# A change to a kernel

A Trainium2 kernel in raw Bass. Each change is traced through the code before it is run; then its result is given, and at the end why.

## The inputs

From the reference program:

~~~python
D_MODEL = 1024
BATCH = 1
SEQ = 2048
DEPTH = 1
CHUNK = 64
N_META = 16
HEAD_DIM = 64
A_HEADS = 8
A_KV_HEADS = 2
A_WINDOW = 128
A_WINDOW_CHUNKS = A_WINDOW // CHUNK
B_HEADS = 8
B_KV_RANK = 128
IDX_HEADS = 8
IDX_DIM = 64
TOPK_MAX = 256
B_Q_BLOCK = 64
D_FF = -(-8 * D_MODEL // (3 * 256)) * 256
DEEPNORM_ALPHA = (2 * DEPTH) ** 0.25
DEEPNORM_BETA = (8 * DEPTH) ** -0.25
A_Q = A_HEADS * HEAD_DIM
A_KV = A_KV_HEADS * HEAD_DIM
B_Q = B_HEADS * HEAD_DIM
IN_COLS = (A_Q, A_KV, A_KV, B_Q, B_KV_RANK, IDX_HEADS * IDX_DIM, IDX_DIM, IDX_HEADS, 2 * D_MODEL)
IN_WIDTH = sum(IN_COLS)
kernel_name = "hybrid_swa_sink_dsa_gated_deepnorm"
_drawn_inputs = setup_inputs
def setup_inputs(seed: int = 0) -> dict:
    key = jax.random.key(seed)
    ks = jax.random.split(key, 24)
    def nrm(k, shape, scale):
        return jax.random.normal(k, shape, jnp.float32) * scale
    beta = DEEPNORM_BETA
    return {
        "x": nrm(ks[0], (BATCH, SEQ, D_MODEL), 1.0),
        "meta_tokens": nrm(ks[1], (N_META, D_MODEL), 1.0),
        "ln0_g": 1.0 + nrm(ks[2], (D_MODEL,), 0.02),
        "ln0_b": nrm(ks[3], (D_MODEL,), 0.02),
        "w_in": nrm(ks[4], (DEPTH, D_MODEL, IN_WIDTH), D_MODEL ** -0.5),
        "b_gate": nrm(ks[5], (DEPTH, 2 * D_MODEL), 0.02),
        "kv_norm_g": 1.0 + nrm(ks[6], (DEPTH, B_KV_RANK), 0.02),
        "w_uk": nrm(ks[7], (DEPTH, B_HEADS, B_KV_RANK, HEAD_DIM), B_KV_RANK ** -0.5),
        "w_uv": nrm(ks[8], (DEPTH, B_HEADS, B_KV_RANK, HEAD_DIM), B_KV_RANK ** -0.5),
        "k_idx_g": 1.0 + nrm(ks[9], (DEPTH, IDX_DIM), 0.02),
        "k_idx_b": nrm(ks[10], (DEPTH, IDX_DIM), 0.02),
        "sinks": nrm(ks[11], (DEPTH, A_HEADS), 0.5),
        "w_o_a": nrm(ks[12], (DEPTH, A_Q, D_MODEL), A_Q ** -0.5 * beta),
        "w_o_b": nrm(ks[13], (DEPTH, B_Q, D_MODEL), B_Q ** -0.5 * beta),
        "w_out": nrm(ks[14], (DEPTH, D_MODEL, D_MODEL), D_MODEL ** -0.5 * beta),
        "ln1_g": 1.0 + nrm(ks[15], (DEPTH, D_MODEL), 0.02),
        "ln1_b": nrm(ks[16], (DEPTH, D_MODEL), 0.02),
        "w_ff_gate": nrm(ks[17], (DEPTH, D_MODEL, D_FF), D_MODEL ** -0.5),
        "w_ff_up": nrm(ks[18], (DEPTH, D_MODEL, D_FF), D_MODEL ** -0.5),
        "w_ff_down": nrm(ks[19], (DEPTH, D_FF, D_MODEL), D_FF ** -0.5 * beta),
        "ln2_g": 1.0 + nrm(ks[20], (DEPTH, D_MODEL), 0.02),
        "ln2_b": nrm(ks[21], (DEPTH, D_MODEL), 0.02),
    }
def setup_inputs(seed=0):
    import zlib
    import numpy as np
    out = dict(_drawn_inputs(seed))
    spreads = {}
    factors = {'meta_tokens': 8.0,
     'b_gate': 8.0,
     'kv_norm_g': 8.0,
     'k_idx_g': 5.134,
     'k_idx_b': 6.364,
     'sinks': 8.0,
     'ln1_g': 2.748,
     'ln1_b': 2.729,
     'ln2_g': 2.953,
     'ln2_b': 2.749}
    for name, (base, spread) in spreads.items():
        noise = np.random.default_rng([zlib.crc32(name.encode()), seed]).standard_normal(out[name].shape)
        drawn = base * np.exp(spread * noise) if base else spread * noise
        out[name] = __import__('jax').numpy.asarray(drawn.astype(out[name].dtype))
    for name, factor in factors.items():
        out[name] = (out[name] * factor).astype(out[name].dtype)
    return out
~~~

## The kernel

This version passes the check below. Parts that the changes do not touch are left out, as marked.

~~~python
from contextlib import ExitStack
import concourse.bass as bass
from concourse import mybir
ALU = mybir.AluOpType
ACT = mybir.ActivationFunctionType
AX = mybir.AxisListType.X
F32 = mybir.dt.float32
F32R = mybir.dt.float32r
I32 = mybir.dt.int32
BF16 = mybir.dt.bfloat16
P = 128
D = 1024
KT = D // P
SEQ = 2048
# ... lines 15 to 17 left out
HEADS = 8
DH = 64
# ... lines 20 to 22 left out
GROUP = 512
# ... lines 24 to 29 left out
START = 1
MARK = -3e38
R_QA, R_KA, R_VA, R_QB, R_CB, R_QI, R_KI, R_WI, R_GATE = 0, 512, 640, 768, 1280, 1408, 1920, 1984, 2048
SPLIT_CHUNKS = 16
GATE_COL = 1992
FIRST_CHUNKS, KEY_CHUNKS = [4, 5, 10, 15, 11, 12, 13, 14], 4
WIN = 2 * CHUNK + CHUNK
WA = META + WIN
TINY, TOP = 2.0 ** -126, 3e38
MANTISSA = 23
EXPONENTS = [64, 32, 16, 8, 4, 2, 1]
ROUNDS = len(EXPONENTS) + 1 + MANTISSA
TILES = SEQ // P
STEPS = TILES * HEADS
# ... lines 44 to 51 stand in the diff
class Scope(ExitStack):
    def __init__(self, nc, tag):
        super().__init__()
        self.nc, self.tag, self.all_sems = nc, tag, []
    def sb(self, name, shape, dt=F32):
        return self.enter_context(self.nc.sbuf_tensor(f"{self.tag}_{name}", shape, dt))
    def ps(self, name, shape):
        return self.enter_context(self.nc.psum_tensor(f"{self.tag}_{name}", shape, F32))
    def sem(self, name):
        self.all_sems.append(self.enter_context(self.nc.semaphore(f"{self.tag}_{name}")))
        return self.all_sems[-1]
    def begin(self, sp):
        for sem in self.all_sems:
            sp.sem_inc(sem, START)
    def sems(self, name, n=2):
        return [self.sem(f"{name}{i}") for i in range(n)]
def matmul3(pe, out, lhs_hi, lhs_lo, rhs_hi, rhs_lo, start, stop):
    pe.matmul(out, lhs_lo, rhs_hi, start=start, stop=False)
    pe.matmul(out, lhs_hi, rhs_hi, start=False, stop=False)
    return pe.matmul(out, lhs_hi, rhs_lo, start=False, stop=stop)
def make_identity(nc, pool, ident, ready):
    pool.memset(ident[:, :], 0.0)
    pool.drain()
    pool.affine_select(out=ident[:, :], in_=ident[:, :], compare_op=ALU.not_equal, fill=1.0, base=0,
                       pattern=[[-1, P]], channel_multiplier=1).then_inc(ready, 1)
def width(t):
    return META + P * (t + 1)
def blocks(t):
    many = -(-width(t) // 1024)
# ... lines 81 to 95 stand in the diff
        index = width(m // HEADS) + 200 if 0 <= m < STEPS else 0
        tally = 2 * width(2 * q + 2) + 600 if q >= 0 and 2 * q + 2 < TILES else 0
# ... lines 98 to 113 stand in the diff
FIRST_OF_LOAD = {k: min(u for u, x in enumerate(UNITS) if x[2] == k) for k in range(len(LOADS))}
LAST_OF_LOAD = {k: max(u for u, x in enumerate(UNITS) if x[2] == k) for k in range(len(LOADS))}
LAST_OF_GROUP = {g: max(u for u, x in enumerate(UNITS) if x[1] == g) for g in range(NG)}
UNIT_STEPS = unit_steps()
def units_in(n):
    return UNIT_STEPS.get(n, [])
def project_and_select(nc, x, meta_tokens, ln0_g, ln0_b, w_in, b_gate, kv_norm_g, k_idx_g, k_idx_b, h0, proj, v_nat, h_kept, c_kept, dist_kept):
    c_nat_kept, c_hi_kept, c_lo_kept = c_kept
    with Scope(nc, "pj") as s:
        h_hi, h_lo = [s.sb(f"h_hi{u}", [P, KT, GROUP], F32R) for u in range(2)], [s.sb(f"h_lo{u}", [P, KT, GROUP], F32R) for u in range(2)]
        ident = s.sb("ident", [P, P])
        half = s.sb("half", [P, 2])
        raw = [s.sb(f"raw{u}", [P, KT, P]) for u in range(2)]
        id_ready = s.sem("id_ready")
# ... lines 128 to 131 left out
        of_search = (s.sem("iota_ready"), s.sem("wi_loaded"), s.sem("wi_ready"), s.sem("widx_ready"), s.sem("qi_loaded"), s.sem("qi_hi"), s.sem("qi_lo"),
                     s.sem("idx_ready"), s.sem("rel_ready"), s.sem("rel_free"), s.sem("idx_done"), s.sems("count_ready"), s.sems("sign_ready"),
                     s.sems("cand_ready"), s.sems("kth_ready"), s.sem("fix_ready"), s.sem("fix_counted"), s.sem("dist_ready"), s.sem("dist_stored"))
# ... lines 135 to 137 left out
        with Scope(nc, "ln") as a:
# ... lines 139 to 176 left out
            with nc.Block() as block:
                @block.sync
                def _(sp):
# ... lines 180 to 207 left out
                    done = 0
                    for i in range(NT):
# ... lines 210 to 218 left out
                        if i >= 2:
                            for _ in sums_behind(i - 2):
                                store_sum(done)
                                done += 1
# ... lines 223 to 226 left out
                    for k in range(done, len(SUMS)):
# ... lines 228 to 234 left out
                def _(pool):
# ... lines 236 to 243 left out
                    def add_shift(i):
                        n = TOKENS[i][1]
                        pool.wait_ge(scaled, i + 1 + START)
                        pool.tensor_tensor(hb[i % 3][0:n, :], hb[i % 3][0:n, :], shift[0:n, :], ALU.add).then_inc(h_ready, 1)
# ... lines 248 to 258 left out
                def _(dve):
                    def statistics(i):
# ... lines 261 to 269 left out
                        dve.tensor_scalar(var_eps[u][0:n, :], mean_var[u][0:n, 1:2], 1e-5, None, ALU.add).then_inc(var_ready, 1)
# ... lines 271 to 288 left out
                def _(pe):
# ... lines 290 to 309 left out
                    done = 0
                    for i in range(NT):
                        turn(i)
                        for _ in sums_behind(i):
                            sums(done)
                            done += 1
                    for k in range(done, len(SUMS)):
                        sums(k)
                @block.scalar
                def _(act):
# ... lines 320 to 322 left out
                    def scale(i):
# ... lines 324 to 326 left out
                        act.activation(hb[i % 3][0:n, :], hb[i % 3][0:n, :], ACT.Copy, scale=rstd[u][0:n, :]).then_inc(scaled, 1)
# ... lines 328 to 342 left out
                    done = 0
                    for i in range(NT):
                        scale(i)
# ... lines 346 to 349 left out
                        if i >= 2:
                            for _ in sums_behind(i - 2):
                                copy_sum(done)
                                done += 1
                    high_part(NT - 1)
                    for k in range(done, len(SUMS)):
                        copy_sum(k)
            done_with = a.all_sems
        with Scope(nc, "se") as a:
            w_hi, w_lo = [a.sb(f"w_hi{u}", [P, KT, P], F32R) for u in range(2)], [a.sb(f"w_lo{u}", [P, KT, P], F32R) for u in range(2)]
            row = [a.sb(f"row{v}", [P, GROUP]) for v in range(3)]
            bias, bias_rows = a.sb("bias", [P, SPLIT_CHUNKS]), a.sb("bias_rows", [SPLIT_CHUNKS, P])
# ... lines 362 to 366 left out
            cn, kn, vn = [a.sb(f"cn{u}", [P, P]) for u in range(2)], [a.sb(f"kn{u}", [P, 2, DH]) for u in range(2)], a.sb("vn", [P, P])
            ch, cl = [a.sb(f"ch{u}", [P, P], F32R) for u in range(2)], [a.sb(f"cl{u}", [P, P], F32R) for u in range(2)]
            query_key = a.sb("query_key", [P, L])
            qi = a.sb("qi", [P, HEADS, P])
            qi_2 = [a.sb(f"qi_2{u}", [P, HEADS, P], F32R) for u in range(2)]
            w_idx = a.sb("w_idx", [P, TILES, HEADS])
            dist = a.sb("dist", [P, L])
            score = [a.sb("score0", [P, 2, L - 2 * P]), a.sb("score1", [P, 2, L])]
            ints = score[1][:, 0, :].bitcast(I32)
            rel = [a.sb(f"rel{u}", [P, WIDEST]) for u in range(RELS)]
            greater, equal = a.sb("greater", [P, L], BF16), a.sb("equal", [P, L], BF16)
            junk_v, junk_s = a.sb("junk_v", [P, L], BF16), a.sb("junk_s", [P, L], BF16)
            wi_all = dist[0:HEADS, 0:SEQ]
            undo = a.sb("undo", [P, 2])
# ... lines 381 to 386 stand in the diff
            acc = [a.ps(f"acc{u}", [P, GROUP]) for u in range(2)]
            nat, back = a.ps("nat", [P, 512]), a.ps("back", [P, 512])
            big_i = [a.ps(f"big_i{u}", [P, 1024]) for u in range(2)]
            (w_loaded, hi_ready, lo_ready, acc_ready, acc_copied, stored, h_loaded, g_loaded, key_loaded, nat_ready, square_ready, var_ready,
             rstd_ready, norm_ready, back_ready, key_hi, key_lo, v_stored, n_stored, c_stored) = of_units
            (iota_ready, wi_loaded, wi_ready, widx_ready, qi_loaded, qi_hi, qi_lo, idx_ready, rel_ready, rel_free, idx_done, count_ready,
             sign_ready, cand_ready, kth_ready, fix_ready, fix_counted, dist_ready, dist_stored) = of_search
            KEY_TILES = [(j, min(P, L - j)) for j in range(0, L, P)]
            NK = len(KEY_TILES)
            def cuts(t):
                many = 1 if width(t) < 400 else max(2, len(blocks(t)))
                size = -(-width(t) // many // META) * META
                return [(a, min(size, width(t) - a)) for a in range(0, width(t), size)]
            idx_at = {item: i for i, item in enumerate((m, b) for m in range(STEPS) for b in range(len(cuts(m // HEADS))))}
            def index_blocks(m):
                return len(cuts(m // HEADS)) if 0 <= m < STEPS else 0
# ... lines 403 to 413 left out
            def one(tile, c):
                return tile[:, c:c + 1]
# ... lines 416 to 421 left out
            with nc.Block() as block:
                @block.sync
                def _(sp):
# ... lines 425 to 450 left out
                    def store_row(u):
                        chunk, g, k = UNITS[u]
# ... lines 453 to 472 left out
                    for n in range(FIRST_STEP, LAST_STEP + 1):
                        m = n + IDX_AHEAD
                        for u in units_in(n):
                            chunk, g, k = UNITS[u]
# ... lines 477 to 493 left out
                    store_row(len(UNITS) - 1)
                    for v in range(3):
                        sp.wait_ge(stored[v], 16 * len(range(v, len(UNITS), 3)) + START)
# ... lines 497 to 502 left out
                def _(pool):
                    pool.iota(ints, pattern=[[-1, L]], base=META, channel_multiplier=1).then_inc(iota_ready, 1)
                    for e in range(MANTISSA):
                        pool.memset(one(powers, e), 2.0 ** -(e + 1))
# ... lines 507 to 515 left out
                    def low_parts(n, quarters):
                        for u in units_in(n):
                            k = UNITS[u][2]
                            if u == LAST_OF_LOAD[k] and k + 2 < len(LOADS):
                                low_part(k + 2, quarters)
# ... lines 521 to 523 left out
                        pool.tensor_tensor(rstd[0:rows, :], var_eps[0:rows, :], half[0:rows, :], ALU.pow).then_inc(rstd_ready, 1)
                    def low_index(t):
                        pool.drain()
                        pool.wait_ge(qi_hi, t + 1 + START)
                        pool.tensor_tensor(qi_2[t % 2][DH:P, :, :], qi[DH:P, :, :], f32(qi_2[t % 2][DH:P, :, :]), ALU.subtract).then_inc(qi_lo, 1)
                        pool.drain()
                    def orient(q, c):
                        w = width(2 * q + c)
                        pool.wait_ge(count_ready[c], (ROUNDS + 1) * (q - 1) + 1 + START)
                        pool.tensor_scalar(one(sign, c), one(count, c), float(2 * TOPK - w if c else TOPK), 2.0, ALU.is_ge, ALU.mult)
                        pool.memset(one(cand, c), -1.0 if c else 1.0)
                        pool.drain()
                        pool.tensor_scalar(one(sign, c), one(sign, c), -1.0, None, ALU.add)
                        pool.drain()
# ... lines 538 to 546 stand in the diff
                            pool.tensor_scalar(one(step, c), one(count, c), one(wanted, c), up - down, ALU.is_ge, ALU.mult)
                            pool.drain()
                            pool.tensor_scalar(one(cand, c), one(step, c), down, one(cand, c), ALU.add, ALU.mult).then_inc(cand_ready[c], 1)
                        elif r == len(EXPONENTS):
                            pool.tensor_scalar(one(step, c), one(count, c), one(wanted, c), 0.5, ALU.is_ge, ALU.mult)
                            pool.drain()
                            pool.tensor_scalar(one(cand, c), one(step, c), 0.5, one(cand, c), ALU.add, ALU.mult)
                            pool.drain()
                            pool.tensor_scalar(one(cand, c), one(cand, c), -TINY if c else TINY, one(cand, c), ALU.is_le if c else ALU.is_ge, ALU.mult)
                            pool.drain()
                            pool.tensor_scalar(steps[:, c, :], powers[:, :], one(cand, c), None, ALU.mult)
# ... lines 558 to 563 stand in the diff
                            pool.drain()
                            if i < MANTISSA - 1:
                                pool.tensor_tensor(one(cand, c), one(base, c), one(step, c), ALU.add).then_inc(cand_ready[c], 1)
                                pool.drain()
                                after = min(i + 2, MANTISSA - 1)
                                pool.tensor_tensor(one(base, c), one(cand, c), steps[:, c, after:after + 1], ALU.subtract)
                            else:
                                pool.tensor_tensor(one(kth, c), one(base, c), one(step, c), ALU.add)
                        pool.drain()
                    def settle_a(q):
                        pool.tensor_scalar(one(undo, 0), one(sign, 0), 1.0, None, ALU.mult)
                        pool.tensor_tensor(one(kth, 0), one(kth, 0), one(sign, 0), ALU.mult)
                        pool.drain()
                        pool.sem_inc(kth_ready[0], 1)
                    def settle_first(q):
                        pool.tensor_scalar(one(undo, 1), one(sign, 1), 1.0, None, ALU.mult)
                        pool.tensor_scalar(one(kth, 1), one(kth, 1), -1.0, None, ALU.mult)
                        pool.drain()
                        pool.tensor_tensor(fix_cand[:, :], one(kth, 1), steps[:, 1, MANTISSA - 1:MANTISSA], ALU.subtract).then_inc(fix_ready, 1)
                        w = width(2 * q + 1)
                        pool.tensor_scalar(one(wanted, 1), one(wanted, 1), 0.5, (w + 1) * 0.5, ALU.mult, ALU.add)
                        pool.drain()
                    def settle_second(q):
                        pool.wait_ge(fix_counted, q + START)
                        pool.tensor_scalar(one(step, 1), fix_count[:, :], one(wanted, 1), steps[:, 1, MANTISSA - 1:MANTISSA], ALU.is_ge, ALU.mult)
                        pool.drain()
                        pool.tensor_tensor(one(kth, 1), one(kth, 1), one(step, 1), ALU.subtract)
                        pool.drain()
                        pool.tensor_tensor(one(kth, 1), one(kth, 1), one(sign, 1), ALU.mult).then_inc(kth_ready[1], 1)
                        pool.drain()
                    def part_a(n, half):
# ... lines 595 to 597 left out
                        elif q:
                            judge(q, 0, r)
                            if r == ROUNDS - 1:
                                settle_a(q)
                    def part_b(n, half):
                        q, r = search_b(n, half)
                        if n >= 0 and n % (2 * HEADS) == 0 and half == 0 and n:
                            settle_second(n // (2 * HEADS))
                        if q and r < 0:
                            orient(q, 1)
                        elif q:
                            judge(q, 1, r)
                            if r == ROUNDS - 1:
                                settle_first(q)
                    low_part(0)
                    low_part(1)
                    low_index(0)
                    for n in range(FIRST_STEP, LAST_STEP + 1):
                        m = n + IDX_AHEAD
                        for u in units_in(n - 1):
# ... lines 618 to 630 stand in the diff
                def _(pe):
                    def turn_keys(j):
                        n = KEY_TILES[j][1]
                        pe.wait_ge(key_loaded, 48 * (j + 1) + START)
                        pe.wait_ge(norm_ready, j + START)
                        pe.wait_ge(square_ready, j + START)
                        pe.transpose(nat[0:n, 0:P], cin[:, 0:n], ident[:, :])
                        pe.transpose(nat[0:n, 2 * P:2 * P + DH], kin[:, 0:n], ident[0:DH, 0:DH])
                        pe.transpose(nat[0:n, P:2 * P], vin[:, 0:n], ident[:, :]).then_inc(nat_ready, 1)
                    def turn_back(j):
                        n = KEY_TILES[j][1]
                        pe.wait_ge(norm_ready, j + 1 + START)
                        pe.wait_ge(key_lo, j + START)
                        pe.transpose(back[:, 0:n], cn[j % 2][0:n, :], ident[0:n, 0:n])
                        pe.transpose(back[:, P:P + n], kn[j % 2][0:n, :, :].rearrange("p a d -> p (a d)"), ident[0:n, 0:n]).then_inc(back_ready, 1)
                    def unit(u):
                        chunk, g, k = UNITS[u]
# ... lines 648 to 676 left out
                    for n in range(FIRST_STEP, LAST_STEP + 1):
                        m = n + IDX_AHEAD + 2
                        for b in range(index_blocks(m)):
                            index(m, b)
                        for u in units_in(n):
# ... lines 682 to 687 left out
                def _(act):
# ... lines 689 to 695 left out
                    def evacuate(u):
                        chunk, g, k = UNITS[u]
                        act.wait_ge(acc_ready, u + 1 + START)
                        if u >= 3:
                            act.wait_ge(stored[u % 3], 16 * (u // 3) + START)
                        if chunk < SPLIT_CHUNKS:
                            act.activation(row[u % 3][:, :], acc[u % 2][:, :], ACT.Copy).then_inc(acc_copied, 1)
                        else:
                            at = chunk - SPLIT_CHUNKS
                            act.activation(row[u % 3][:, :], acc[u % 2][:, :], ACT.Sigmoid, bias=bias[:, at:at + 1]).then_inc(acc_copied, 1)
# ... lines 706 to 724 left out
                    def rectify(m, b):
                        i = idx_at[m, b]
                        wb = cuts(m // HEADS)[b][1]
                        act.wait_ge(idx_ready, i + 1 + START)
                        if i >= RELS:
                            act.wait_ge(rel_free, i - RELS + 1 + START)
                        act.activation(rel[i % RELS][:, 0:wb], big_i[i % 2][:, 0:wb], ACT.Relu).then_inc(rel_ready, 1)
                    def orient(q):
                        t = 2 * q + 1
                        act.wait_ge(idx_done, t + 1 + START)
                        act.wait_ge(fix_ready, q - 1 + START)
                        act.activation(junk_s[:, 0:width(t)], score_of(t), ACT.Sign, accum_out=one(count, 1)).then_inc(count_ready[1], 1)
                    def flip(q):
                        t = 2 * q + 1
                        act.wait_ge(sign_ready[1], q + START)
# ... lines 740 to 747 stand in the diff
                        if q and r < 0:
                            orient(q)
                        elif q:
                            if r == 0:
                                flip(q)
                            tally(q, r)
                    high_part(0)
                    high_part(1)
                    act.wait_ge(wi_ready, 1 + START)
                    act.activation(w_idx[:, :, :], back[:, 0:TILES * HEADS].rearrange("p (t h) -> p t h", h=HEADS), ACT.Copy,
                                   scale=HEADS ** -0.5 * DH ** -0.5)
                    act.activation(bias[:, :], back[:, P:P + SPLIT_CHUNKS], ACT.Copy)
                    act.drain()
                    act.sem_inc(widx_ready, 1)
                    high_index(0)
                    for n in range(FIRST_STEP, LAST_STEP + 1):
                        m = n + IDX_AHEAD
# ... lines 765 to 787 stand in the diff
                        n = KEY_TILES[j][1]
                        dve.wait_ge(square_ready, j + 1 + START)
                        dve.bn_stats(stats[0:n, :], nat[0:n, 2 * P:2 * P + DH])
                        dve.drain()
                        dve.bn_aggr(mean_var[0:n, :], stats[0:n, :])
                        dve.drain()
                        dve.tensor_scalar(var_eps[0:n, 1:2], mean_var[0:n, 1:2], 1e-5, None, ALU.add)
                        dve.tensor_scalar(var_eps[0:n, 0:1], square[0:n, :], 1.0 / P, 1e-6, ALU.mult, ALU.add)
                        dve.drain()
                        dve.sem_inc(var_ready, 1)
                        dve.wait_ge(rstd_ready, j + 1 + START)
                        if j >= 2:
                            dve.wait_ge(n_stored[j % 2], 16 * (j // 2) + START)
                        if j >= 2:
# ... lines 802 to 807 left out
                        dve.tensor_tensor(kn[j % 2][0:n, 0, :], kn[j % 2][0:n, 1, :], kb[0:n, :], ALU.add)
# ... lines 809 to 815 left out
                    def sum_index(m, b):
# ... lines 817 to 823 left out
                        else:
                            dve.scalar_tensor_tensor(out=out, in0=rel[i % RELS][:, 0:wb], scalar=w_idx[:, t, h:h + 1], in1=out,
                                                     op0=ALU.mult, op1=ALU.add).then_inc(rel_free, 1)
# ... lines 827 to 831 left out
                    def orient(q):
                        dve.wait_ge(kth_ready[0], q - 1 + START)
                        dve.tensor_scalar(junk_v[:, 0:width(2 * q)], score_of(2 * q), 0.0, None, ALU.is_ge, ALU.add, accum_out=one(count, 0)).then_inc(count_ready[0], 1)
                    def flip(q):
                        dve.wait_ge(sign_ready[0], q + START)
                        dve.tensor_scalar(score_of(2 * q), score_of(2 * q), one(sign, 0), None, ALU.mult)
                        dve.drain()
                    def tally(q, r):
                        t = 2 * q
                        dve.wait_ge(cand_ready[0], ROUNDS * (q - 1) + r + 1 + START)
                        dve.tensor_scalar(junk_v[:, 0:width(t)], score_of(t), one(cand, 0), None, ALU.is_ge, ALU.add,
                                          accum_out=one(count, 0)).then_inc(count_ready[0], 1)
                    def tally_fix(q):
                        t = 2 * q + 1
                        dve.wait_ge(fix_ready, q + START)
                        dve.tensor_scalar(greater[:, 0:width(t)], score_of(t), fix_cand[:, :], None, ALU.is_ge, ALU.add,
                                          accum_out=fix_count[:, :]).then_inc(fix_counted, 1)
                    def restore(t):
                        c, x = t % 2, score_of(t)
                        dve.wait_ge(kth_ready[c], t // 2 + START)
                        dve.tensor_scalar(x, x, one(undo, c), None, ALU.mult)
                        dve.drain()
                    def mark_above(t):
                        c, w, x = t % 2, width(t), score_of(t)
                        dve.tensor_scalar(greater[:, 0:w], x, one(kth, c), None, ALU.is_gt, ALU.add, accum_out=one(above, c))
                        dve.drain()
                    def mark_equal(t):
                        c, w, x = t % 2, width(t), score_of(t)
                        dve.tensor_scalar(equal[:, 0:w], x, one(kth, c), None, ALU.is_equal)
                        dve.tensor_scalar(one(left, c), one(above, c), -1.0, float(TOPK), ALU.mult, ALU.add)
                        dve.drain()
                    def number_equal(t):
                        c, w, x = t % 2, width(t), score_of(t)
                        dve.tensor_tensor_scan(x, equal[:, 0:w], equal[:, 0:w], 0.0, ALU.add, ALU.max)
                        dve.drain()
                    def choose(t):
                        c, w, x = t % 2, width(t), score_of(t)
                        dve.scalar_tensor_tensor(out=equal[:, 0:w], in0=x, scalar=one(left, c), in1=equal[:, 0:w], op0=ALU.is_le, op1=ALU.mult)
                        dve.drain()
                    def join(t):
                        w = width(t)
                        dve.tensor_tensor(equal[:, 0:w], equal[:, 0:w], greater[:, 0:w], ALU.add)
# ... lines 874 to 880 left out
                    def first_pair():
# ... lines 882 to 889 left out
                        dve.tensor_scalar(one(kth, 1), eights[:, 2, 0:1], -1.0, None, ALU.mult)
# ... lines 891 to 917 left out
                    def distances(t):
# ... lines 919 to 922 left out
                        dve.scalar_tensor_tensor(out=dist[:, 0:w], in0=query_key[:, 0:w], scalar=float(P * t), in1=hidden[:, 0:w], op0=ALU.add, op1=ALU.max)
# ... lines 924 to 928 left out
                    def part_a(n, half):
                        q, r = search_a(n, half)
                        if q and r < 0:
                            orient(q)
                        elif q:
                            if r == 0:
                                flip(q)
                            tally(q, r)
                    dve.wait_ge(iota_ready, 1 + START)
                    dve.tensor_copy(query_key[:, :], ints)
                    dve.drain()
                    dve.wait_ge(widx_ready, 1 + START)
                    dve.wait_ge(g_loaded, 48 + START)
                    for n in range(FIRST_STEP, LAST_STEP + 1):
                        m = n + IDX_AHEAD
# ... lines 944 to 950 stand in the diff
                            if u < NK:
                                normalize(u)
                        t, at = selected(n)
                        if t:
                            select(t, at, 0)
                        for b in range(index_blocks(m))[:1]:
                            sum_index(m, b)
                        part_a(n, 1)
                        for b in range(index_blocks(m))[1:]:
                            sum_index(m, b)
                        if index_blocks(m) and m % HEADS == HEADS - 1:
                            hide(m // HEADS)
                        if t:
# ... lines 964 to 968 left out
def attention(nc, proj, v_nat, w_uk, w_uv, sinks, attn, c_kept, dist_kept):
    c_nat_kept, c_hi_kept, c_lo_kept = c_kept
    with Scope(nc, "at") as s:
# ... lines 972 to 1027 left out
        def log_blocks(n):
            return len(blocks(n // HEADS)) if n < STEPS else 0
        turn_order, log_order = [], [("log", n, b) for n in range(2) for b in range(log_blocks(n))] + [("log", 2, 0)]
        for n in range(STEPS):
            t, h = divmod(n, HEADS)
            turn_order += transposed_in(n)[0] + transposed_in(n)[1]
            if h == 1:
                log_order.append(("window", t, 0))
            log_order += [("log", n + 2, b) for b in range(1, log_blocks(n + 2))[:1]]
            if h == 1:
                log_order.append(("window", t, 1))
            log_order += [("log", n + 2, b) for b in range(2, log_blocks(n + 2))]
            if n + 3 < STEPS:
                log_order.append(("log", n + 3, 0))
        turn_order += [("out", TILES - 1, 0), ("out", TILES - 1, 1)]
        turn_at = {item: divmod(i, 2)[::-1] for i, item in enumerate(turn_order)}
        pt_at = {item: divmod(i, PT)[::-1] for i, item in enumerate(x for x in turn_order if x[0] != "out")}
        log_at = {item: i for i, item in enumerate(log_order)}
        misc_order = [("absorbed", 0, 0), ("absorbed", 0, 1)]
        for t in range(TILES):
            misc_order += [("product_b", t - 1)] * (t > 0) + [("absorbed", t + 1, 0), ("absorbed", t + 1, 1)] * (t + 1 < TILES)
            misc_order.append(("product_a", t))
        misc_order.append(("product_b", TILES - 1))
        misc_at = {item: i for i, item in enumerate(misc_order)}
        def of_parity(tile, n):
            return tile[:, :, :].rearrange("p (j e) q -> p j e q", e=2)[:, :, n, :]
        with nc.Block() as block:
# ... lines 1055 to 1118 left out
            def _(pool):
# ... lines 1120 to 1143 left out
                def divisor_a(t):
                    pool.wait_ge(exp_a, 4 * (t + 1) + START)
                    pool.tensor_tensor(rden_a[:, :], den_a[:, :], sink_e[:, :], ALU.add).then_inc(sink_used, 1)
# ... lines 1147 to 1154 left out
                for n in range(STEPS):
# ... lines 1156 to 1170 left out
            def _(pe):
# ... lines 1172 to 1208 left out
                def transpose(item):
# ... lines 1210 to 1213 left out
                    elif f == 0:
# ... lines 1215 to 1220 left out
                    else:
                        for m, (a, rows) in enumerate(fours(n // HEADS)[f]):
                            last = pe.transpose(turn[u][0:rows, m * P:m * P + P], u_b[n % 3][:, a:a + rows], ident[:, :])
                    last.then_inc(turn_ready[u], 1)
                def weigh(item):
# ... lines 1226 to 1240 left out
                    else:
                        w = width(n // HEADS)
                        for m, (a, rows) in enumerate(fours(n // HEADS)[f]):
# ... lines 1244 to 1267 left out
                for n in range(STEPS):
# ... lines 1269 to 1304 left out
                    if n + 3 < STEPS:
                        logits(n + 3, 0)
                for item in transposed_in(STEPS - 1)[1]:
# ... lines 1308 to 1312 left out
            def _(act):
# ... lines 1314 to 1320 left out
                def latent_exp(n):
# ... lines 1322 to 1324 left out
                    act.activation(u_b[n % 3][:, 0:width(t)], u_b[n % 3][:, 0:width(t)], ACT.Exp, bias=min_b[:, c, len(blocks(t)) - 1:len(blocks(t))],
                                   scale=-1.0, accum_out=den_b[:, c:c + 1]).then_inc(p_ready, 1)
                def window_exp(t, n):
# ... lines 1328 to 1330 left out
                    for h in (2 * n, 2 * n + 1):
                        last = act.activation(u_a[:, h, :], u_a[:, h, :], ACT.Exp, bias=bias_a[:, h:h + 1], scale=2.0 ** -(h + 1),
                                              accum_out=den_a[:, h:h + 1])
                    last.then_inc(exp_a, 1)
                def evacuate(item):
                    u, k = turn_at[item]
                    v, kv = pt_at[item]
                    kind, n, f = item
                    four = fours(n // HEADS)[f] if kind == "latent" else [(0, WH)] * 4
                    rows, many = four[0][1], len(four)
                    act.wait_ge(turn_ready[u], k + 1 + START)
                    act.wait_ge(pt_free[v], kv + START)
                    act.activation(p_t[v][0:rows, 0:many, :], turn[u][0:rows, 0:many * P].rearrange("p (m q) -> p m q", m=many),
                                   ACT.Copy).then_inc(turn_free[u], 1)
# ... lines 1345 to 1364 left out
                for n in range(STEPS):
                    t, h = divmod(n, HEADS)
                    turned = transposed_in(n)
                    for item in turned[0][:2]:
                        store(item[2], item[1]) if item[0] == "out" else evacuate(item)
                    for item in turned[0][2:]:
                        store(item[2], item[1]) if item[0] == "out" else evacuate(item)
# ... lines 1372 to 1377 left out
                    if n + 1 < STEPS:
                        latent_exp(n + 1)
                    for item in turned[1][:2]:
                        evacuate(item)
                    for item in turned[1][2:]:
                        evacuate(item)
# ... lines 1384 to 1388 left out
                evacuate_context(STEPS - 1)
# ... lines 1390 to 1393 left out
            def _(dve):
# ... lines 1395 to 1411 left out
                def latent(n, b):
# ... lines 1413 to 1424 left out
                    dve.tensor_tensor_reduce(u_b[n % 3][:, a0:a0 + wb], big_l[i % 2][:, 0:wb], dist[t % 2][:, a0:a0 + wb], 2.0 ** -(h + 1),
                                             min_b[:, c, b - 1:b] if b else TOP, ALU.add, ALU.min, min_b[:, c, b:b + 1]).then_inc(log_free, 1)
# ... lines 1427 to 1433 left out
                def window(t, n):
                    if n == 0:
# ... lines 1436 to 1438 left out
                        dve.tensor_scalar(dist_a[:, 0:META], ints[:, 0:META], float(P * t), None, ALU.add)
# ... lines 1440 to 1463 left out
                for n in range(STEPS):
                    t, h = divmod(n, HEADS)
                    if n + 2 < STEPS:
# ... lines 1467 to 1479 left out
def mix_and_ffn(nc, proj, attn, h0, h1_turned_d, h1_nat, w_o_a, w_o_b, w_out, ln1_g, ln1_b, w_gate, w_up, w_down, ln2_g, ln2_b, out):
    with Scope(nc, "ff") as s:
# ... lines 1482 to 1494 left out
        part_a, part_b = s.sb("part_a", [P, GROUP]), s.sb("part_b", [P, GROUP])
        mixed = [s.sb(f"mixed{u}", [P, GROUP]) for u in range(2)]
        silu, feature = [part_a, part_b], mixed[0]
# ... lines 1498 to 1525 left out
        order = []
        for g in range(NG):
            for n in range(KT):
                order.append((n % 2, ("mix", g, n)))
                if g and 1 <= n <= TPG:
                    order.append((2 + (n - 1) % 2, ("turn", g - 1, n - 1)))
            order += [(a, ("sum", g, a)) for a in range(TPG)]
        order += [(a, ("turn", NG - 1, a)) for a in range(TPG)]
        pair_at = {}
        for a in range(TPG):
            for i, item in enumerate(x for p, x in order if p == a):
                pair_at[item] = (a, i)
        FREED1 = [sum(p == a for p, _ in order) for a in range(TPG)]
        def piece(tile, k):
            return tile[:, bass.ds(k, 1), :].rearrange("p a c -> p (a c)")
        with nc.Block() as block:
            @block.sync
            def _(sp):
# ... lines 1544 to 1566 left out
                for n, v in enumerate((ln1_g, ln1_b)):
# ... lines 1568 to 1620 left out
            def _(act):
# ... lines 1622 to 1625 left out
                def high_block(g, b):
                    if b < 2 * KT:
                        high_part(b % 2, use1(g, b), loaded1(g, b))
                    elif g + 1 < NG:
# ... lines 1630 to 1721 left out
                for j in range(NG):
                    for i in range(3):
# ... lines 1724 to 1726 left out
                        elif i == 2:
                            act.wait_ge(h1_ready, TPG * NG + START)
                            for n, v in enumerate((ln2_g, ln2_b)):
# ... lines 1730 to 1763 left out
            def _(dve):
# ... lines 1765 to 1767 left out
                def mix(g, n):
# ... lines 1769 to 1773 left out
                    dve.tensor_tensor(part_b[:, :], bank[:, 2 * pair + 1, :], gates[u][:, 1, :], ALU.mult)
# ... lines 1775 to 1779 left out
                    dve.tensor_tensor(mixed[u][:, :], part_a[:, :], part_b[:, :], ALU.add).then_inc(mix_ready, 1)
                    dve.drain()
                def add(tile, a):
                    for b in range(2):
                        last = dve.scalar_tensor_tensor(out=tile[:, a, b * 512:b * 512 + 512], in0=tile[:, a, b * 512:b * 512 + 512],
                                                        scalar=ALPHA, in1=bank[:, 2 * a + b, :], op0=ALU.mult, op1=ALU.add)
                    last.then_inc(pair_free[a], 1)
                    dve.drain()
                def add1(g):
                    dve.wait_ge(h0_loaded, 16 * (g + 1) + START)
                    for a in range(TPG):
                        dve.wait_ge(sums_ready, TPG * g + a + 1 + START)
                        add(resid[g % 2], a)
                def normalize(stage, tile, a, done):
# ... lines 1794 to 1798 left out
                    dve.tensor_scalar(var_eps[:, a:a + 1], mean_var[:, a, 1:2], 1e-5, None, ALU.add).then_inc(var_ready, 1)
# ... lines 1800 to 1803 left out
                    dve.scalar_tensor_tensor(out=tile[:, a, :], in0=tile[:, a, :], scalar=rstd[:, a:a + 1], in1=ln[1][:, :],
                                             op0=ALU.mult, op1=ALU.add).then_inc(done, 1)
# ... lines 1806 to 1835 left out
                for a in range(TPG):
                    dve.wait_ge(sums_ready, TPG * last + a + 1 + START)
                    add(resid[last % 2], a)
# ... lines 1839 to 1849 left out
                def add2(j):
                    if j:
                        dve.wait_ge(resid_loaded, 16 * j + START)
                    for a in range(TPG):
                        dve.wait_ge(sums_ready, TPG * (NG + j) + a + 1 + START)
                        add(resid[(j + 1) % 2], a)
# ... lines 1856 to 1876 left out
            def _(pe):
# ... lines 1878 to 1880 left out
                def turned(dst, u, first, count, hi, lo, hi_first, waits=None):
                    for c in range(count):
# ... lines 1883 to 1885 left out
                        last = matmul3(pe, dst, w_hi[u][:, w], w_lo[u][:, w], hi[:, hi_first + c, :], lo[:, hi_first + c, :],
                                       c == 0, c == count - 1)
# ... lines 1888 to 1894 left out
                def natural(u, first, last_one, hi, lo, at, order=range(TPG), free=None):
                    for a in order:
# ... lines 1897 to 1953 left out
def build(nc, x, meta_tokens, ln0_g, ln0_b, w_in, b_gate, kv_norm_g, w_uk, w_uv, k_idx_g, k_idx_b, sinks, w_o_a, w_o_b,
# ... lines 1955 to 1960 left out
    c_kept = (nc.dram_tensor("c_nat_kept", (L, P), F32, kind="Internal").ap(), nc.dram_tensor("c_hi_kept", (P, L), F32, kind="Internal").ap(),
              nc.dram_tensor("c_lo_kept", (P, L), F32, kind="Internal").ap())
# ... lines 1963 to 1973 left out
def kernel(**inputs):
# ... lines 1975 to 1979 left out
    for name in _INS:
        a = np.ascontiguousarray(inputs[name])
        arrays[f"in_{name}"] = a
        args.append(nc.dram_tensor(f"in_{name}", a.shape, mybir.dt.from_np(a.dtype), kind="ExternalInput").ap())
    args.append(nc.dram_tensor("out_0", (1, SEQ, D), F32, kind="ExternalOutput").ap())
# ... lines 1985 to 1987 left out
~~~

## The check

Each version is built for the chip and then run in the instruction-level simulator with its race detector on. The run must end, and the outputs must be finite and agree with the reference within bounds. A version can fail by a data race, a semaphore race, a deadlock, NaN or inf, wrong values, a read of memory that it has not written, or a refusal by the build. The simulator fills memory that was never written with NaN and refuses most reads of bytes that still belong to an earlier tile.

## Change 1, to the kernel above

~~~diff
--- before.py
+++ after.py
@@ -44,8 +44,8 @@
 WH = WA // 2
 PT = 4
 IDX_AHEAD = 4 * HEADS
-FIRST_STEP, LAST_STEP = -IDX_AHEAD - 5, STEPS - HEADS - 1
-SINGLES = 5
+FIRST_STEP, LAST_STEP = -IDX_AHEAD - 6, STEPS - HEADS - 1
+RELOAD_STEPS = 3
 WIDEST, RELS = 976, 3
 def f32(ap):
     return ap.bitcast(F32)
@@ -81,15 +81,8 @@
     size = -(-width(t) // many // META) * META
     return [(a, min(size, width(t) - a)) for a in range(0, width(t), size)]
 def unit_order():
-    paired, single = OTHERS[:-SINGLES], OTHERS[-SINGLES:]
-    order = [(c, g) for c in paired for g in (2, 3)] + [(c, 2) for c in single] + [(c, 3) for c in single]
-    order += [(c, 0) for c in OTHERS[:SINGLES]] + [(c, 1) for c in OTHERS[:SINGLES]] + [(c, g) for c in OTHERS[SINGLES:] for g in (0, 1)]
-    loads, units = [], []
-    for i, (c, g) in enumerate(order):
-        if i == 0 or order[i - 1][0] != c:
-            loads.append(c)
-        units.append((c, g, len(loads) - 1))
-    return units, loads
+    units = [(c, g, k) for k, c in enumerate(OTHERS) for g in (2, 3)]
+    return units + [(c, g, len(OTHERS) + k) for k, c in enumerate(OTHERS) for g in (0, 1)], 2 * OTHERS
 def unit_steps():
     def columns(n):
         m, (t, h), (q, at) = n + IDX_AHEAD, divmod(n, HEADS), divmod(n + HEADS, 2 * HEADS)
@@ -98,16 +91,19 @@
         chosen = [1, 2, 1, 2, 1, 1, 1, 0][h] * width(t + 1) if 0 < t < TILES - 1 else 0
         return 200 + 1.2 * index + tally + chosen
     steps, lead, passed, total = {}, -FIRST_STEP - IDX_AHEAD, 0, sum(columns(n) for n in range(-IDX_AHEAD, LAST_STEP + 1))
-    done = 0
+    done = half_done = 0
     for n in range(FIRST_STEP, LAST_STEP + 1):
         passed += columns(n) if n >= -IDX_AHEAD else 0
-        due = n - FIRST_STEP + 1 if n < -IDX_AHEAD else lead + (len(UNITS) - lead) * passed / total + 0.01
-        m = n + IDX_AHEAD + 3
+        due = n - FIRST_STEP + 1 if n < -IDX_AHEAD else lead + (len(UNITS) - lead) * passed / total + 0.01 + (n >= LAST_STEP - 8)
+        m = n + IDX_AHEAD + 4
         if m >= 0 and m % HEADS == 0 and m < STEPS:
             due = max(due, m // HEADS + 3)
-        many = min(int(due), len(UNITS)) - done
+        many = min(int(due) - done, 1, len(UNITS) - done)
+        if done == len(UNITS) // 2 and n <= half_done + RELOAD_STEPS:
+            many = 0
         steps[n] = list(range(done, done + many))
         done += many
+        half_done = n if many and done == len(UNITS) // 2 else half_done
     return steps
 OTHERS = [0, 1, 2, 3, 6, 7, 8, 9] + list(range(SPLIT_CHUNKS, 2 * SPLIT_CHUNKS))
 UNITS, LOADS = unit_order()
@@ -381,6 +377,7 @@
             count, wanted, sign = a.sb("count", [P, 2]), a.sb("wanted", [P, 2]), a.sb("sign", [P, 2])
             step, base, cand = a.sb("step", [P, 2]), a.sb("base", [P, 2]), a.sb("cand", [P, 2])
             kth, fix_count, fix_cand = a.sb("kth", [P, 2]), a.sb("fix_count", [P, 1]), a.sb("fix_cand", [P, 1])
+            limit, verdict = a.sb("limit", [P, 1]), a.sb("verdict", [P, 1])
             above, left = a.sb("above", [P, 2]), a.sb("left", [P, 2])
             powers, steps = a.sb("powers", [P, MANTISSA]), a.sb("steps", [P, 2, MANTISSA])
             eights = a.sb("eights", [P, 3, 8])
@@ -538,9 +535,14 @@
                         span = 2 * TOPK - 1 - w
                         pool.tensor_scalar(one(wanted, c), one(sign, c), float(span if c else span * 0.5), 0.0 if c else (w + 1) * 0.5, ALU.mult, ALU.add)
                         pool.drain()
+                        if c:
+                            pool.tensor_scalar(limit[:, :], one(wanted, c), -1.0, 0.5, ALU.mult, ALU.add)
+                            pool.drain()
                         pool.sem_inc(sign_ready[c], 1)
                         pool.sem_inc(cand_ready[c], 1)
                     def judge(q, c, r):
+                        if c and len(EXPONENTS) < r < ROUNDS - 1:
+                            return
                         pool.wait_ge(count_ready[c], (ROUNDS + 1) * (q - 1) + 2 + r + START)
                         if r < len(EXPONENTS):
                             up, down = 2.0 ** EXPONENTS[r], 2.0 ** -EXPONENTS[r]
@@ -558,6 +560,12 @@
                             pool.drain()
                             pool.tensor_tensor(one(base, c), one(cand, c), steps[:, c, 1:2], ALU.add)
                             pool.tensor_tensor(one(cand, c), one(cand, c), steps[:, c, 0:1], ALU.add).then_inc(cand_ready[c], 1)
+                        elif c:
+                            pool.tensor_scalar(one(step, c), one(count, c), one(wanted, c), -1.0, ALU.is_ge, ALU.add)
+                            pool.drain()
+                            pool.tensor_tensor(one(step, c), one(step, c), steps[:, c, MANTISSA - 1:MANTISSA], ALU.mult)
+                            pool.drain()
+                            pool.tensor_tensor(one(kth, c), one(cand, c), one(step, c), ALU.add)
                         else:
                             i = r - len(EXPONENTS) - 1
                             pool.tensor_scalar(one(step, c), one(count, c), one(wanted, c), steps[:, c, i:i + 1], ALU.is_ge, ALU.mult)
@@ -618,13 +626,13 @@
                             if u < NK:
                                 inverse_root(u)
                         part_a(n, 0)
-                        low_parts(n - 2, [0])
+                        low_parts(n - 3, [0])
                         part_b(n, 0)
-                        low_parts(n - 2, [1])
+                        low_parts(n - 3, [1])
                         part_a(n, 1)
-                        low_parts(n - 2, [2])
+                        low_parts(n - 3, [2])
                         part_b(n, 1)
-                        low_parts(n - 2, [3])
+                        low_parts(n - 3, [3])
                         if m >= 0 and m % HEADS == 4 and m // HEADS + 1 < TILES:
                             low_index(m // HEADS + 1)
                 @block.tensor
@@ -740,8 +748,14 @@
                         act.activation(score_of(t), score_of(t), ACT.Identity, scale=one(sign, 1))
                         act.drain()
                     def tally(q, r):
-                        t = 2 * q + 1
-                        act.wait_ge(cand_ready[1], ROUNDS * (q - 1) + r + 1 + START)
+                        t, i = 2 * q + 1, r - len(EXPONENTS) - 1
+                        if i <= 0:
+                            act.wait_ge(cand_ready[1], (len(EXPONENTS) + 2) * (q - 1) + r + 1 + START)
+                        else:
+                            act.activation(verdict[:, :], one(count, 1), ACT.Sign, bias=limit[:, :])
+                            act.drain()
+                            act.activation(one(cand, 1), verdict[:, :], ACT.Identity, scale=steps[:, 1, i:i + 1], bias=one(cand, 1))
+                            act.drain()
                         act.activation(junk_s[:, 0:width(t)], score_of(t), ACT.Sign, bias=one(cand, 1), accum_out=one(count, 1)).then_inc(count_ready[1], 1)
                     def part_b(n, half):
                         q, r = search_b(n, half)
@@ -765,23 +779,24 @@
                         part_b(n, 0)
                         for b in range(index_blocks(m + 1))[:1]:
                             rectify(m + 1, b)
-                        part_b(n, 1)
-                        for b in range(index_blocks(m + 1))[1:]:
-                            rectify(m + 1, b)
-                        for u in units_in(n - 1):
+                        for u in units_in(n - 2):
                             k = UNITS[u][2]
                             evacuate(u)
                             if 0 < u <= NK:
                                 high_keys(u - 1)
                             if u == LAST_OF_LOAD[k] and k + 2 < len(LOADS):
                                 high_part(k + 2)
+                        part_b(n, 1)
+                        for b in range(index_blocks(m + 1))[1:]:
+                            rectify(m + 1, b)
                         for u in units_in(n):
                             if u < NK:
                                 squares(u)
                         if m >= 0 and m % HEADS == 3 and m // HEADS + 1 < TILES:
                             high_index(m // HEADS + 1)
-                    for u in units_in(LAST_STEP):
-                        evacuate(u)
+                    for n in (LAST_STEP - 1, LAST_STEP):
+                        for u in units_in(n):
+                            evacuate(u)
                 @block.vector
                 def _(dve):
                     def normalize(j):
@@ -944,7 +959,7 @@
                         if measured(n) is not None and n > 0:
                             distances(measured(n))
                         part_a(n, 0)
-                        for u in units_in(n - 2):
+                        for u in units_in(n - 3):
                             if 0 < u <= NK:
                                 low_keys(u - 1)
                         for u in units_in(n - 1):
~~~

### Trace

1. Hunks, in order.
- Constants: `FIRST_STEP` becomes `-IDX_AHEAD - 6`, that is -38. `RELOAD_STEPS = 3` appears and `SINGLES` goes.
- `unit_order`: every chunk with groups 2,3, then every chunk with groups 0,1, and `2 * OTHERS` loads.
- `unit_steps`: at most one unit a step, a pause at the half, a small boost near the end.
- New `limit`, `verdict`, both [P, 1].
- Pool `orient` writes `limit` when c is 1. `judge` returns early for c=1 and r of 8 to 29. A new last-round branch writes `kth`.
- Pool `low_parts` goes from `n - 2` to `n - 3`.
- ACT `tally` forms `verdict` and `cand` itself for i > 0.
- ACT evacuates `units_in(n - 2)`, now before `part_b(n, 1)`. The tail evacuates two steps.
- DVE `low_keys` goes to `units_in(n - 3)`.

2. Does the new order name each unit and load once? `OTHERS` has 8 + 16 = 24 chunks, so units number 48 + 48 = 96 and loads 48. Unit 0 is (0, 2, load 0), unit 47 ends load 23, unit 48 starts load 24, unit 95 ends load 47. `LAST_OF_LOAD` and `LAST_OF_GROUP` are derived from the list, so they follow it.

3. Does the cap of one unit a step lose units? Steps run -38 to 119, which is 158 for 96 units. The first six steps give `due` of 1 to 6. At n = 119 `passed` equals `total`, so `due` is 96 + 0.01 + 1. The extra 1 from n = 111 gives slack for a step skipped by the cap or the three-step pause. The pause makes `many = 0`, not a lost unit. The lines that load the second half of `h` are left out, so their waits cannot be read.

4. Can the later evacuation block PE? If unit u is issued by PE at step n and unit u-2 at step n-2 (the closest possible), ACT copies u-2 at its step n. Before that copy ACT does `part_b(n, 0)` and `rectify(m + 1, b)` for index n+33. PE issues that index at its step n-1, since its `m` is `n + IDX_AHEAD + 2`. No edge points back.

5. Weights: if u is the last of load k and sits at step n, then u-2 is the last of load k-1 at step n-2. `high_part(k + 1)` falls at ACT step n and its low part at Pool step n+1, while PE wants load k+1 at step n+1. Pool's quarters at n+1 follow tallies that ACT reaches after evacuating `units_in(n - 1)`, that is u-1. PE's `index` calls for that step stand before its units. No cycle shows in the printed lines; `low_part` and the body of `unit` are left out. Keys shift alike: `high_keys(u - 1)` after `evacuate(u)` at n+2, `low_keys` at n+3.

6. Tail: the last loop step evacuates `units_in(117)`, and the loop over `(LAST_STEP - 1, LAST_STEP)` takes 118 and 119. All 96 are copied, as `store_row(len(UNITS) - 1)` needs.

7. Semaphore counts of search 1. `ROUNDS` is 7 + 1 + 23 = 31. Pool increments `cand_ready[1]` in `orient` (1), r = 0 to 6 (7) and r = 7 (1), so 9 a pair, equal to `len(EXPONENTS) + 2`. ACT at r=0 waits for 1, at r=7 for 8, at r=8 (i=0) for 9. ACT raises `count_ready[1]` once in `orient` and 31 times in `tally`, 32 a pair. Pool at r=30 waits for 32(q-1) + 32, the last tally. These counts agree.

8. Values. `wanted` is `sign * span`, an integer for c=1, and the count is an integer, so count + 0.5 - wanted is never 0 and Sign gives ±1. The old path at i=0 made `cand0 + steps1 + ge * steps0` with steps0 = 2 × steps1, which is the tested candidate ± steps1. The new line at i=1 does the same. The old end was cand - step22 + ge × step22; the new one is cand + (ge - 1) × step22. Equal.

9. Cross-engine reuse. ACT first writes `cand` at r=9, after its r=8 wait on `cand_ready`, which is attached to Pool's last write of `cand`. Pool reads `cand` at r=30 behind `count_ready`. The next pair's `limit` is written after ACT's `orient` count, which waits for `fix_ready`. `limit` is written and drained by Pool before `sign_ready`, before ACT's first read at r=9. Operands are [P, 1] SBUF floats, legal for an ACTIVATE.

10. Is ACT ordered against itself? Round r ends with `act.activation(junk_s..., accum_out=one(count, 1)).then_inc(count_ready[1], 1)`. Round r+1, for i > 0, begins with `act.activation(verdict[:, :], one(count, 1), ACT.Sign, bias=limit[:, :])`. Previously each tally waited on `cand_ready[1]`, which Pool raised only after waiting for the count. That round trip was the order; it is gone for r = 9 to 30.

11. Does a drain replace it? One `act.drain()` follows the write of `verdict` and one follows the write of `cand`. None stands between the write of `count` and its read. The Trainium skill's VectorE page says that a same-engine read-after-write with no semaphore reads stale, and names a ScalarE accumulator output used by the next op as a case. Strict FIFO issue therefore does not close it.

12. Could something between the rounds do it? Take r=9. After half 0 comes at most `rectify(m + 1, b)` and a unit, whose printed waits (`idx_ready`, `rel_free`, `acc_ready`, `stored`) come from PE, DVE or the store, not from this tally. In the last pair m + 1 = n + 33 reaches 128 at n = 95, so `index_blocks(m + 1)` is 0 and no `rectify` remains. `settle_second` at n = 16q places the last search around steps 96 to 111. At half 1 to the next half 0, `squares` and `high_index` are empty there, so two tallies stand directly next to each other. The exact `search_b` mapping is left out, but some neighbours of this sort exist in 22 rounds.

13. The code's own dependent pairs show the discipline: `flip` writes `score_of(t)` and calls `act.drain()` before the tally reads it, and the new lines drain `verdict` before use. Only the read of `count` lacks this.

14. Weighing: schedule, counts and arithmetic close on the printed lines. The unordered write and read of `count[:, 1]` on ACT occurs on every schedule from the first pair's r=9, and the race detector should report it before any output is compared. Stale values would come second. What remains doubtful is whether the detector judges the accumulator write of one ACT instruction against the next. Forecast: a data race.

Verdict before the run: it fails with a data race (chance of passing: 27 in 100).

### Result

The version failed with a data race.

~~~text
RaceCondition: Single-core race (core 0)
READ(se_count) without proper synchronization with prior op WRITE(se_count) which is Activation instruction #218, but this READ is only synchronized with Activation instructions through #216.
Prior Instruction I-9249 : ACT Activation wait:S[pj_cand_ready1]>=10 out=[dt.bfloat16@se_junk_s_set:[[2064, 128], [1, 528]], dt.float32@se_count_set+1:[[2, 128], [1, 1]]] in=[dt.float32@se_score1_set+2064:[[4128, 128], [1, 528]], dt.float32@se_cand_set+1:[[2, 128], [1, 1]], 1, 0] func=ActivationFunctionType.Sign  update:S[pj_count_ready1]++1
Current Instruction I-9253 : ACT Activation out=[dt.float32@se_verdict_set:[[1, 128], [1, 1]]] in=[dt.float32@se_count_set+1:[[2, 128], [1, 1]], dt.float32@se_limit_set:[[1, 128], [1, 1]], 1, 0] func=ActivationFunctionType.Sign 
~~~

## Trying a fix

Steps 10 and 11 found this fault: prior I-9249, Activation #218, writes `se_count` column 1 as the tally at r=8, and current I-9253 reads it for `se_verdict` at r=9. The new read needs completion of the accumulator write; a drain in the `else` branch serves every such round.

~~~diff
--- before.py
+++ after.py
@@ -753,4 +753,5 @@
                             act.wait_ge(cand_ready[1], (len(EXPONENTS) + 2) * (q - 1) + r + 1 + START)
                         else:
+                            act.drain()
                             act.activation(verdict[:, :], one(count, 1), ACT.Sign, bias=limit[:, :])
                             act.drain()
~~~

The drain completes the preceding tally before `count` is read, and also before `cand` and `junk_s` are written again. The two later drains already cover `verdict` and `cand`. No semaphore count or memory size changes, and a drain waits only for earlier ACT work. The risk is a fault the race hid, in the reordered units, the reload of `h` or the keys, whose bodies are partly left out. The printed waits close, so a pass is likelier. Chance of passing: 77 in 100.

The patched version passed the check.

The run bears out that the missing order before the read of `count` was the fault, and it shows no second fault behind it; it was not made on a chip. The patch cures the fault and keeps the change whole. The new drain also waits out ACT's other earlier work in rounds 9 to 30, as the drain after `verdict` already did. A wait on `count_ready[1]` for `(ROUNDS + 1) * (q - 1) + 1 + r + START` at the same place would be narrower.

## Why change 1 failed

The deciding rule is in the Trainium skill's VectorE page: queue order alone does not make a same-engine read-after-write safe. Before the change, Pool's wait for the count ahead of `cand_ready[1]` protected these lines. The skill's PSUM page has a drain wait until the engine is idle.

A chip would likely be harmed where two tallies stand directly next to each other: that VectorE page measured a ScalarE accumulator output read stale, there as the next op's `scale`, here as its input.

The trace in hindsight. Steps 10 and 11 decided it and hold. The message names the first pair's r = 9, as step 14 forecast, and settles that step's doubt whether the detector judges an accumulator output against the next ACT read.

Step 5 is false where it says "Pool's quarters at n+1 follow tallies that ACT reaches after evacuating": only `low_parts(n - 3, [3])` stands after `part_b(n, 1)`; quarters 0 to 2 stand before it. In the rounds r = 8 to 29 `judge` returns for c=1 before its wait, so there `part_b(n, 1)` gives quarter 3 no such order either. The conclusion of step 5 does not depend on this.

Steps 3, 5 and 12 rested partly on left-out lines (loads of `h`, `low_part`, `search_b`). The patched version contradicts none of their conclusions.

To carry over. When a cross-engine round trip is replaced by work on one engine, check each result, accumulator outputs included, that a later instruction on that engine reads: a drain or a semaphore wait must stand between the write and the read, even where the other new writes are drained.
